# A change to a kernel

A Trainium2 kernel in raw Bass. Each change is traced through the code before it is run; then its result is given, and at the end why.

## The inputs

From the reference program:

~~~python
D_MODEL = 1024
BATCH = 1
SEQ = 256
DEPTH = 2
N_MEM = 256
HEAD_DIM = 64
SWA_HEADS = 8
SWA_KV_HEADS = 2
SWA_GROUP = SWA_HEADS // SWA_KV_HEADS
WINDOW = 128
SB_HEADS = 8
SB_BLOCK = 128
HGRN_HEAD_DIM = 128
HGRN_HEADS = D_MODEL // HGRN_HEAD_DIM
HGRN_CHUNK = 32
XA_HEADS = 4
XA_HEAD_DIM = D_MODEL // XA_HEADS
D_FF = 128 * ((8 * D_MODEL // 3 + 127) // 128)
CONV_WIDTH = 3
ROPE_THETA = 10000.0
EPS = 1e-6
N_EVEN = (DEPTH + 1) // 2
N_ODD = DEPTH // 2
SWA_Q_W = SWA_HEADS * HEAD_DIM
SWA_KV_W = SWA_KV_HEADS * HEAD_DIM
SB_W = SB_HEADS * HEAD_DIM
AB_IN = SWA_Q_W + 2 * SWA_KV_W + 3 * SB_W
AB_OUT = SWA_Q_W + SB_W
N_MIXERS = 2
POOL_WINDOWS = (2, 4, 8, 16)
POOL_GROUPS = len(POOL_WINDOWS)
POOL_GROUP_DIM = D_MODEL // POOL_GROUPS
N_HEADS = 16
N_KV_GROUPS = 4
HEADS_PER_GROUP = N_HEADS // N_KV_GROUPS
HEAD_DIM_2 = D_MODEL // N_HEADS
Q_DIM = N_HEADS * HEAD_DIM_2
KV_DIM = N_KV_GROUPS * HEAD_DIM_2
N_BRANCHES = 3
CMP_STRIDE = 16
CMP_BLOCK = 2 * CMP_STRIDE
def setup_inputs(seed=0):
    out = dict(first_inputs(seed))
    for name, value in second_inputs(seed + 1).items():
        if name != "x":
            out[name + "_2"] = value
    return out
def setup_inputs(seed=0):
    import zlib
    import numpy as np
    out = dict(_drawn_inputs(seed))
    spreads = {}
    factors = {'norm_cross': 8.0,
     'norm_mem': 5.31,
     'swa_q_norm': 5.954,
     'swa_k_norm': 7.579,
     'hgrn_o_norm': 3.441,
     'xa_q_norm': 8.0,
     'xa_k_norm': 7.681,
     'nsa_pe_k_2': 23.017,
     'nsa_pe_v_2': 3.737,
     'swa_sinks': 8.0}
    for name, (base, spread) in spreads.items():
        noise = np.random.default_rng([zlib.crc32(name.encode()), seed]).standard_normal(out[name].shape)
        drawn = base * np.exp(spread * noise) if base else spread * noise
        out[name] = __import__('jax').numpy.asarray(drawn.astype(out[name].dtype))
    for name, factor in factors.items():
        out[name] = (out[name] * factor).astype(out[name].dtype)
    return out
~~~

## The kernel

This version passes the check below. Parts that the changes do not touch are left out, as marked.

~~~python
from contextlib import ExitStack
import concourse.bass as bass
import numpy as np
from concourse import mybir
F32 = mybir.dt.float32
F32R = mybir.dt.float32r
I32 = mybir.dt.int32
U32 = mybir.dt.uint32
ALU = mybir.AluOpType
ACT = mybir.ActivationFunctionType
AX = mybir.AxisListType.X
P = 128
T = 256
D = 1024
NB = D // P
BLK = T
SLOT = 16 * P
QUARTERS = 4
BANKS = 3
RAWS = 6
DEPTH = 4
# ... lines 22 to 61 left out
PHASES, PER_EXPERT, SLOTS = plan()
ARENA = 53184
FIRST = SLOTS - 8 * PER_EXPERT
# ... lines 65 to 84 left out
def build(nc, stream, x_in, mem_in, pos_in, params, consts, stage_consts, w1_in, out):
    ctx = ExitStack()
    with ctx:
# ... lines 88 to 98 left out
        def sem(name):
            return ctx.enter_context(nc.semaphore(name))
# ... lines 101 to 108 left out
        hf = sb("hf", NB * BLK)
        rstd = sb("rstd", BLK)
# ... lines 111 to 128 left out
        ps = ctx.enter_context(nc.psum_tensor("ps", [P, 8, 512], F32))
        assert used[0] <= nc.sbuf_base, (used[0], nc.sbuf_base)
        def C(name, a=0, n=None):
            at, size = CONST[name]
            return const[:, at + a:at + (size if n is None else a + n)]
        def R(name, a=0, n=1):
            return par[:, PARAM[name][0] + a:PARAM[name][0] + a + n]
        def W(block, n=1):
            return work[:, block * BLK:(block + n) * BLK]
        def Wc(col, n):
            return work[:, col:col + n]
        def xb(b, n=1):
            return x[:, b * BLK:(b + n) * BLK]
# ... lines 142 to 149 left out
        banks_drained = sem("banks_drained")
# ... lines 151 to 153 left out
        acc_drained = sem("acc_drained")
        dve_step = sem("dve_step")
# ... lines 156 to 169 left out
        squares_ready = sem("squares_ready")
        squares_folded = sem("squares_folded")
        x_folded = sem("x_folded")
        key_squares_folded = sem("key_squares_folded")
        sums_ready = sem("sums_ready")
        rstd_ready = sem("rstd_ready")
# ... lines 176 to 182 stand in the diff
        pool_added = sem("pool_added")
        pool_first = sem("pool_first")
# ... lines 185 to 302 left out
        def past_last(e, part, s):
            return e == EXPERTS - 1 and part == 1 and s + DEPTH >= PHASES["moe_down1"].n
        slot_weight = lambda e: small[:, 480 + e:481 + e]
        FEW_GATE = 48 * BLK
        SWA_U, XA_U, NSA_U = 0, (4, 6), 8
# ... lines 308 to 313 stand in the diff
        NSA_SLOTS = (4, 5, 0, 1, 2, 3, 6, 8, 7, 9)
# ... lines 315 to 347 left out
        HI_AT = {0: 0, 2: 1, 3: 2, 4: 3, "hg": 4, 6: 5, 7: 6, "pool": 7, "ln0": 8, "ln1": 9}
        SCALED_AT = {2: 0, 3: 1, "hg": 2, 6: 3, 7: 4, "ln": 5}
        HG_RSTD = 448
# ... lines 351 to 457 left out
        def _(pool):
            def split_lo(g, e=0, odd=0):
                pool.wait_ge(hi_ready, e * PER_EXPERT + (g + 1))
                nc.gpsimd.tensor_tensor(wlo[g % RAWS][:, :], raw[g % RAWS][:, :], whi[hi_at(g, odd)][:, :].bitcast(F32),
                                        ALU.subtract).then_inc(lo_ready[g % RAWS], 1)
# ... lines 463 to 475 left out
        def _(act):
            chain = [0]
            def link(ins):
                chain[0] += 1
                ins.then_inc(act_step, 1)
                act.wait_ge(act_step, chain[0])
            def split_hi(g, e=0, odd=0):
                act.wait_ge(raw_loaded[g % RAWS], e * (16 * PER_EXPERT // RAWS) + 16 * (g // RAWS + 1))
                if g >= DEPTH:
                    act.wait_ge(slot_used, e * PER_EXPERT + (g - DEPTH + 1))
                nc.scalar.activation(whi[hi_at(g, odd)][:, :], raw[g % RAWS][:, :], ACT.Copy).then_inc(hi_ready, 1)
            def split_phase(name, then=None):
                ph = PHASES[name]
                for s in range(ph.n):
                    split_hi(ph.g + s + DEPTH)
                    if then is not None and s in then:
                        then[s]()
            def load_log_exp():
                act.preload_act_table_set("natural_log_exp_and_others")
            def norm_act(n, count, eps):
                act.wait_ge(sums_ready, n + 1)
                link(nc.scalar.activation(rstd[:, :], ps[:, 7, 0:BLK], ACT.Ln, scale=1.0 / count, bias=eps_ap(eps)))
                nc.scalar.activation(rstd[:, :], rstd[:, :], ACT.Exp, scale=-0.5).then_inc(rstd_ready, 1)
            def round_quarter(c, src):
                nc.scalar.activation(hh[:, c * 512:(c + 1) * 512], src[:, c * 512:(c + 1) * 512], ACT.Copy).then_inc(hi_done, 1)
            def rms_act(n):
                norm_act(n, D, 1e-6)
                for c in range(QUARTERS):
                    act.wait_ge(norm_scaled, QUARTERS * SCALED_AT[n] + c + 1)
                    round_quarter(c, hf)
            def round_gained(c, at):
                for b in (2 * c, 2 * c + 1):
                    ins = nc.scalar.activation(hh[:, b * BLK:(b + 1) * BLK], xb(b), ACT.Copy, scale=R("norm_mix", at + b))
# ... lines 509 to 520 stand in the diff
                    ins.then_inc(done, 1)
                for c in range(QUARTERS):
                    act.wait_ge(norm_scaled, QUARTERS * (SCALED_AT["ln"] + i) + c + 1)
                    if last:
# ... lines 525 to 536 stand in the diff
                act.wait_ge(negmax_ready, u + 1)
                probs, s0 = PROBS[u % 3], STATS[u % 3]
                if kind == "swa":
                    nc.scalar.activation(small[:, s0 + 12:s0 + 16], small[:, s0 + 8:s0 + 12], ACT.Exp)
                for h in range(4):
                    ins = nc.scalar.activation(probs[:, h * 256:h * 256 + nk], scores[:, h],
                                               ACT.Exp, scale=1.0 if kind == "nsa" else score_scale(kind), bias=small[:, s0 + h:s0 + h + 1],
# ... lines 544 to 563 left out
            def ffn_act(layer, conv, before_last=None):
                for i in range(4):
                    ph = PHASES[f"ffn{layer}_{i}"]
                    if ph.kind == "down":
# ... lines 568 to 573 stand in the diff
                        if conv:
                            gate = Wc(512 * ((ph.g + s) % BANKS), BLK)
                            act.wait_ge(banks_drained, ph.e + s + 1)
                            nc.scalar.activation(gate, gate, ACT.Silu).then_inc(gate_act, 1)
                        else:
                            silu_gate(ph, s)
                        split_hi(ph.g + s + DEPTH)
                    if i == 2:
                        load_log_exp()
# ... lines 583 to 589 left out
            def xa_act(layer, before):
# ... lines 591 to 594 left out
                def mem_squares():
                    act.wait_ge(mem_loaded, 16 * (layer + 1))
                    for c in range(QUARTERS):
                        nc.scalar.activation(hf[:, c * 512:(c + 1) * 512], W(24 + 2 * c, 2), ACT.Square).then_inc(squares_ready, 1)
                mem_squares()
                split_phase(before, {1: lambda: norm_act(layer * 4 + 1, D, 1e-6)})
                def key_squares():
                    act.wait_ge(banks_drained, kv.e + 4)
                    nc.scalar.activation(W(32, 8), W(0, 8), ACT.Square).then_inc(xa_key_squares, 1)
                def head_rstd_of(n, block, bank, banks_read):
# ... lines 605 to 607 left out
                    nc.scalar.activation(r, r, ACT.Exp, scale=-0.5).then_inc(xa_rstd, 1)
# ... lines 609 to 690 left out
            def log_decays():
# ... lines 692 to 694 left out
                for h in range(8):
                    ins = nc.scalar.activation(HG_D[0][:, h * BLK:(h + 1) * BLK], W(8 + h), ACT.Ln,
                                               scale=small[:, 440 + h:441 + h], bias=small[:, 432 + h:433 + h])
# ... lines 698 to 708 left out
            for s in range(hg.n):
                if s in (9, 11):
# ... lines 711 to 714 left out
                    for tt in range(2):
                        nc.scalar.activation(hg_values[:, tt * 1024 + pair * 512:tt * 1024 + (pair + 1) * 512],
                                             ps[:, value_banks("hg_in", pair)[tt], :], ACT.Copy,
                                             scale=small[:, HG_RSTD + tt:HG_RSTD + tt + 1]).then_inc(banks_drained, 1)
# ... lines 719 to 736 left out
            def out_squares(c):
                act.wait_ge(hg_o, c + 1)
                nc.scalar.activation(hf[:, c * 512:(c + 1) * 512], ps[:, c, :], ACT.Square).then_inc(hg_osq, 1)
            def out_log(c):
                act.wait_ge(hg_osum, c + 1)
                nc.scalar.activation(W(8 + 2 * c, 2), ps[:, 4 + c, :], ACT.Ln, scale=1.0 / 128, bias=C("eps6")).then_inc(hg_ln, 1)
            def out_rstd(c):
                act.wait_ge(hg_ln, c + 1)
                nc.scalar.activation(W(8 + 2 * c, 2), W(8 + 2 * c, 2), ACT.Exp, scale=-0.5).then_inc(hg_orstd, 1)
# ... lines 746 to 768 left out
            ffn_act(1, True)
            for g in range(QUARTERS):
                act.wait_ge(acc_drained, QUARTERS + g + 1)
                nc.scalar.activation(pool_sums(1)[:, 2 * g:2 * g + 2, POOL_PAD:POOL_PAD + 1], xb(2 * g, 2).rearrange("p (b t) -> p b t", b=2)[:, :, 0:1],
                                     ACT.Copy).then_inc(pool_first, 1)
            for g in range(QUARTERS):
# ... lines 775 to 786 stand in the diff
            def cmp_hidden_silu():
# ... lines 788 to 793 left out
            def cmp_exponentials():
                act.wait_ge(cmp_shifted, 1)
                rows = CMP_P.rearrange("p (a c) -> p a c", c=32)[:, :, 0:NCMP]
                nc.scalar.activation(rows, rows, ACT.Exp).then_inc(cmp_exp, 1)
            def cmp_probs_kept():
                act.wait_ge(cmp_turned, 1)
# ... lines 800 to 807 stand in the diff
            act.wait_ge(top2_diff, 1)
            nc.scalar.activation(small[:, 504:506], small[:, 504:506], ACT.Exp).then_inc(top2_exp, 1)
# ... lines 810 to 812 left out
            def few_keep_y(e):
                act.wait_ge(slot_used, e * PER_EXPERT + (FIRST + PER_EXPERT))
                at_least(act, spread_out, e * 2)
                nc.scalar.activation(FEW_Y_HI, banks(3), ACT.Identity, scale=slot_weight(e)).then_inc(y_hi, 1)
# ... lines 817 to 848 left out
            with act.Else():
                def expert(e, odd):
                    for part in range(2):
                        gu, down = PHASES[f"moe_gu{part}"], PHASES[f"moe_down{part}"]
                        for s in range(gu.n):
# ... lines 854 to 857 left out
                            split_hi(gu.g + s + DEPTH, e, odd)
                        for s in range(down.n):
# ... lines 860 to 865 stand in the diff
            mm = nc.tensor.matmul
# ... lines 867 to 874 left out
            def keep_warm(bank, n):
                for _ in range(n):
                    mm(ps[:, bank, 0:BLK], zero[:, :], zero[:, :].unsqueeze(1).to_broadcast([P, 2, P]), start=True, stop=True)
            def proj_slot(ph, s, e=0, h=None, odd=0, idle=0, norm=None, first=0, src=None):
# ... lines 879 to 883 left out
                if norm is not None:
                    keep_warm(bank, 6)
                    pe.wait_ge(rstd_ready, norm + 1)
                keep_warm(bank, idle)
                waits = h is not None and s == first
# ... lines 889 to 914 left out
            def proj_pe(name, h, then=None, idle=0, norm=None):
                ph = PHASES[name]
                for s in range(ph.n):
                    if name in VALUES and 0 <= s - VALUES[name] < VALUE_SLOTS[name]:
                        value_slot(name, s)
                    else:
                        proj_slot(ph, s, h=h, idle=0 if s else idle, norm=None if s else norm)
                    if then is not None and s in then:
                        then[s]()
# ... lines 924 to 948 left out
            def acc_zero(start, stop):
                for b in range(4):
# ... lines 951 to 962 stand in the diff
            def two_part_norm_pe(n, k):
                pe.wait_ge(squares_folded, k)
                for b in range(2):
                    mm(ps[:, 7, 0:BLK], C("ones"), hf[:, b * BLK:(b + 1) * BLK], start=(b == 0), stop=False)
                pe.wait_ge(squares_ready, QUARTERS * (n + 1))
# ... lines 968 to 988 stand in the diff
                    ph = PHASES[f"ffn{layer}_{i}"]
                    if ph.kind == "gu":
                        for s in range(ph.n):
                            first = i == 0 and s == 0
                            proj_slot(ph, s, h=h if i == 0 else None, idle=idle if first else 0, norm=norm if first else None)
                        a0 = ph.a
                    else:
                        if i == 1:
                            acc_zero(True, False)
                        for s in range(ph.n):
                            if i == 3 and s == ph.n - 1:
                                down_last(ph, s, a0)
                            else:
                                down_slot(ph, s, a0)
            def turn(dst, src):
                return nc.tensor.transpose(dst, src, ident)
            def softmax_pe(kind, u0, o0, q_at, k_at, v_at, cmp=None, between=None):
                us = units(kind)
                branches = 2 if kind == "nsa" else 1
                for step in range(len(us) + 4):
                    if step < len(us):
# ... lines 1010 to 1015 left out
                        if kind == "nsa" and step == 1:
                            pe.wait_ge(banks_drained, PHASES["nsa_in"].e + PHASES["nsa_in"].n)
# ... lines 1018 to 1272 left out
            for g in range(4):
                keep_warm(7, 0 if g else 20)
                pe.wait_ge(h_ready, QUARTERS * 12 + g + 1)
                for b in range(2):
                    for c in range(2):
                        w = slice(((g * 2 + b) * 2 + c) * P, ((g * 2 + b) * 2 + c + 1) * P)
                        m = slice((2 * g + c) * BLK, (2 * g + c + 1) * BLK)
# ... lines 1280 to 1288 stand in the diff
                pe.wait_ge(x_ready, QUARTERS * 2)
                for tt in range(2):
# ... lines 1291 to 1294 left out
            def group_copies():
# ... lines 1296 to 1301 left out
            def half_turn(n, p):
                pe.wait_ge(banks_drained, e_nsa + p + 1)
                if n >= 4:
                    pe.wait_ge(nsa_roped, n - 3)
                for b in range(2):
                    last = mm(ps[:, ROPE_BANK[n], b * 256:(b + 1) * 256], C("rot"), W(ROPED[n] + b), start=True, stop=True)
                last.then_inc(rope_rot, 1)
            def hidden_layers():
# ... lines 1310 to 1323 left out
            def compressed_half_turn():
                half_turn(3, 5)
                pe.wait_ge(cmp_kv_copied, 1)
                mm(ps[:, 7, 352:412], C("rot"), small[:, 288:348], start=True, stop=True).then_inc(cmp_rot, 1)
# ... lines 1328 to 1338 left out
            def compressed_turns():
                half_turn(5, 7)
                pe.wait_ge(cmp_probs, 1)
# ... lines 1342 to 1348 stand in the diff
            pe.wait_ge(mask_rounded, 2)
# ... lines 1350 to 1356 left out
            def nsa_compressed(g, h, qt):
                tile, rows = 4 * qt + 2 * (h % 2) + h // 2, slice(32 * g, 32 * g + NCMP)
                return rstd[rows, 0:64], CMP_PT[rows, tile * P:(tile + 1) * P]
            softmax_pe("nsa", NSA_U, NSA_O,
                       lambda g, h, qt: W(2 * g + h // 2)[64 * (h % 2):64 * (h % 2) + 64, qt * P:(qt + 1) * P],
                       nsa_key,
# ... lines 1363 to 1369 stand in the diff
                if b % 2 == 0:
# ... lines 1371 to 1448 left out
            def few_expert(e):
                pe.wait_ge(gathered, e + 1)
                for part in range(2):
# ... lines 1452 to 1466 left out
                    for s in range(down.n):
# ... lines 1468 to 1477 left out
                        if part == 1 and e % 2 and e < EXPERTS - 1 and s in (0, 2):
                            if s == 0:
                                pe.wait_ge(y_added, e * 2 + 1)
# ... lines 1481 to 1489 stand in the diff
                pe.wait_ge(x_tokens_lo, 2)
# ... lines 1491 to 1494 left out
                keep_warm(7, 22)
# ... lines 1496 to 1502 stand in the diff
                for n in range(4):
                    last = mm(ps[:, n, :], C("ones"), Wc(n * 512, 512), start=True, stop=True)
# ... lines 1505 to 1525 left out
                def expert(e, odd):
                    for part in range(2):
# ... lines 1528 to 1530 left out
                        for s in range(down.n):
# ... lines 1532 to 1538 stand in the diff
            V = nc.vector
            def step(ins):
                chain[0] = chain[0] + 1
                ins.then_inc(order[0], 1)
            def sync():
                dve.wait_ge(order[0], chain[0])
            def link(ins):
                step(ins)
                sync()
            def split_lo(g, e=0, odd=0):
                dve.wait_ge(hi_ready, e * PER_EXPERT + (g + 1))
                V.tensor_tensor(wlo[g % RAWS][:, :], raw[g % RAWS][:, :], whi[hi_at(g, odd)][:, :].bitcast(F32),
                                ALU.subtract).then_inc(lo_ready[g % RAWS], 1)
# ... lines 1552 to 1554 left out
            def proj_scaled(name, n, then=None):
                ph = PHASES[name]
                for s in range(ph.n):
                    split_lo(ph.g + s + AHEAD)
                    if s == 0:
                        dve.wait_ge(rstd_ready, n + 1)
# ... lines 1561 to 1571 left out
            def proj_add(name, alpha=1.0, square=None, then=None):
                ph = PHASES[name]
                for s in range(ph.n):
# ... lines 1575 to 1577 left out
                    if square is not None:
                        dve.wait_ge(banks_drained, ph.e + s + 1)
                        squares(x[:, :], s)
                        if s in (1, 2):
                            dve.wait_ge(squares_ready, QUARTERS * square + s + 1)
                            if s == 1:
                                step(fold_into(0, 512))
                            else:
                                sync()
                                fold_into(0, 1024).then_inc(squares_folded, 1)
# ... lines 1588 to 1590 left out
            def xs(s):
                return x[:, s * 512:s * 512 + 512]
            def q4(t, c):
                return t[:, c * 512:(c + 1) * 512]
            def squares(src, c):
                V.tensor_tensor(q4(hf, c), q4(src, c), q4(src, c), ALU.mult).then_inc(squares_ready, 1)
            def fold_into(a, b, width=512):
                return V.tensor_tensor(hf[:, a:a + width], hf[:, a:a + width], hf[:, b:b + width], ALU.add)
            def fold_squares(n):
                dve.wait_ge(squares_ready, QUARTERS * (n + 1))
                step(fold_into(0, 512))
# ... lines 1602 to 1611 stand in the diff
            def staged(*stages):
                done = {}
                for t in range(QUARTERS + len(stages) - 1):
                    for j, stage_of in enumerate(stages):
                        c = t - j
                        if 0 <= c < QUARTERS:
                            if j:
                                dve.wait_ge(order[0], done[j - 1, c])
# ... lines 1620 to 1623 left out
            def to_lo(src):
                return lambda c: V.tensor_tensor(q4(hl, c), q4(src, c), q4(hh, c).bitcast(F32), ALU.subtract).then_inc(h_ready, 1)
# ... lines 1626 to 1629 left out
            def low_gained(n, c, at):
                dve.wait_ge(hi_done, QUARTERS * HI_AT[n] + c + 1)
# ... lines 1632 to 1638 left out
            def rms_norm(n, src, gain, at):
                dve.wait_ge(rstd_ready, n + 1)
                for c in range(QUARTERS + 1):
                    if c < QUARTERS:
                        for b in (2 * c, 2 * c + 1):
                            ins = V.scalar_tensor_tensor(out=hf[:, b * BLK:(b + 1) * BLK], in0=src[:, b * BLK:(b + 1) * BLK],
                                                         scalar=R(gain, at + b), in1=rstd[:, :], op0=ALU.mult, op1=ALU.mult)
                        ins.then_inc(norm_scaled, 1)
# ... lines 1647 to 1675 stand in the diff
                s0 = STATS[u % 3]
                dve.wait_ge(scores_ready, u + 1)
# ... lines 1678 to 1684 left out
                V.tensor_tensor(small[:, s0 + 8:s0 + 12], small[:, s0:s0 + 4], R("sinks", 4 * g, 4), ALU.add).then_inc(negmax_ready, 1)
# ... lines 1686 to 1729 left out
            def evacuate(blocks, col, outputs, width=P):
                b0, n = blocks
                view = lambda t: t[:, :].rearrange("p (b c) -> p b c", b=NB)[:, b0:b0 + n, col:col + width]
                src = outputs[:, 0:n * width].rearrange("p (b c) -> p b c", b=n)
                link(V.tensor_copy(view(hh), src))
                V.tensor_tensor(view(hl), src, view(hh).bitcast(F32), ALU.subtract).then_inc(o_drained, 1)
            def conv_ffn(layer, l, alpha, after=None):
                conv = l is not None
# ... lines 1738 to 1780 left out
                for c in range(QUARTERS):
# ... lines 1782 to 1785 left out
                    if after is not None and c == QUARTERS - 1:
                        after(0)
                    V.scalar_tensor_tensor(out=xs(c), in0=xs(c), scalar=alpha, in1=ps[:, 3 + c, :], op0=ALU.mult,
                                           op1=ALU.add).then_inc(acc_drained, 1)
# ... lines 1790 to 1798 stand in the diff
                dve.wait_ge(acc_drained, QUARTERS * (layer + 1))
            def split_act(s, f):
                at = slice(s * BLK, (s + 1) * BLK)
                link(V.tensor_copy(ahi[:, at], f))
                V.tensor_tensor(alo[:, at], f, ahi[:, at].bitcast(F32), ALU.subtract).then_inc(act_ready, 1)
            def xa(layer, before):
                mem, kv, u0 = W(24, 8), PHASES[f"kv{layer}"], XA_U[layer]
                out = PHASES[before]
                def mem_halves():
                    mem_to_hi = lambda c: step(V.tensor_copy(alo[:, c * 512:(c + 1) * 512], q4(mem, c)))
                    lo_at = lambda c: alo[:, 2048 + c * 512:2560 + c * 512] if c < 3 else ahi[:, 2048:2560]
                    mem_to_lo = lambda c: V.tensor_tensor(lo_at(c), q4(mem, c), alo[:, c * 512:(c + 1) * 512].bitcast(F32),
                                                          ALU.subtract).then_inc(h_ready, 1)
                    sync()
                    staged(mem_to_hi, mem_to_lo)
                def mem_norm():
                    dve.wait_ge(rstd_ready, layer * 4 + 2)
# ... lines 1816 to 1818 left out
                for s in range(out.n):
# ... lines 1820 to 1822 left out
                    drain(out, s, lambda bank, s: V.scalar_tensor_tensor(out=xs(s), in0=xs(s), scalar=1.0, in1=ps[:, bank, :],
# ... lines 1824 to 2123 left out
            def mixed(g):
                V.scalar_tensor_tensor(out=r3(q4(hf, g), 2), in0=own(sums[(g + 1) % 2], g)[:, :, pad:], scalar=1.0 / (2 << g), in1=own(xp, g),
                                       op0=ALU.mult, op1=ALU.subtract).then_inc(pool_mixed, 1)
            def low(g):
                dve.wait_ge(hi_done, QUARTERS * HI_AT["pool"] + g + 1)
                low_quarter(g, hf)
            staged(double(0), double(1), double(2), double(3), shorter, mixed, low)
            for g in range(4):
# ... lines 2132 to 2136 left out
                for c in (2 * g, 2 * g + 1):
                    ins = V.scalar_tensor_tensor(out=xb(c), in0=ps[:, c // 2, (c % 2) * BLK:(c % 2 + 1) * BLK],
                                                 scalar=R("pool_scale", c), in1=xb(c), op0=ALU.mult, op1=ALU.add)
                ins.then_inc(pool_added if g < 3 else banks_drained, 1)
# ... lines 2141 to 2153 stand in the diff
                    lanes = Wc(CMP_COLS[br], 8 * CMP_LANE).rearrange("p (j c) -> p j c", c=CMP_LANE)
                    step(V.tensor_copy(lanes[:, :, 64:66], R(pe_name, 0, 16).rearrange("p (n j) -> p j n", n=2)))
# ... lines 2156 to 2177 left out
            def cmp_rope():
                dve.wait_ge(cmp_rot, 1)
                dve.wait_ge(cmp_kv_copied, 1)
                rope(small[:, 288:348], ps[:, 7, 352:412], 4, C("cend_cos"), C("cend_sin"), small[:, 348:408]).then_inc(cmp_roped, 1)
            def cmp_softmax():
# ... lines 2183 to 2193 left out
                V.tensor_tensor(rows, rows, wide(small[:, 512:544]), ALU.subtract).then_inc(cmp_shifted, 1)
# ... lines 2195 to 2238 left out
            softmax_dve("nsa", NSA_U, NSA_O, lambda g: (2 * g, 2))
            attention_whole(NSA_O + 8)
# ... lines 2241 to 2251 stand in the diff
            for tt in range(2):
                step(V.max(small[:, 464 + 8 * tt:472 + 8 * tt], small[:, 448 + 8 * tt:456 + 8 * tt]))
# ... lines 2254 to 2256 left out
            V.tensor_tensor(small[:, 504:506], small[:, 465:474:8], small[:, 464:473:8], ALU.subtract).then_inc(top2_diff, 1)
# ... lines 2258 to 2266 left out
            def tokens_low(tt):
                cols = slice(tt * 1024, (tt + 1) * 1024)
                dve.wait_ge(x_tokens, tt + 1)
                V.tensor_tensor(FEW_TOK_LO[:, cols], banks(3 + 2 * tt), FEW_TOK_HI[:, cols].bitcast(F32), ALU.subtract).then_inc(x_tokens_lo, 1)
            def expert_weights():
# ... lines 2272 to 2281 left out
                V.tensor_tensor(small[:, 576:592], small[:, 576:592], small[:, 592:608], ALU.add).then_inc(routed, 1)
# ... lines 2283 to 2291 left out
            with dve.If(few_flag(dve)):
# ... lines 2293 to 2374 left out
                for c in range(QUARTERS):
                    dve.wait_ge(spread_out, 2 * EXPERTS - 1 + c // 2)
                    V.tensor_tensor(xs(c), xs(c), ps[:, (5, 6, 3, 4)[c], :], ALU.add).then_inc(acc_drained, 1)
            with dve.Else():
# ... lines 2379 to 2410 left out
                for c in range(QUARTERS):
                    V.scalar_tensor_tensor(out=xs(c), in0=xs(c), scalar=ALPHA, in1=ps[:, 3 + c, :], op0=ALU.mult,
# ... lines 2413 to 2418 stand in the diff
    k, n = m.shape
# ... lines 2420 to 2523 left out
~~~

## The check

Each version is built for the chip and then run in the instruction-level simulator with its race detector on. The run must end, and the outputs must be finite and agree with the reference within bounds. A version can fail by a data race, a semaphore race, a deadlock, NaN or inf, wrong values, a read of memory that it has not written, or a refusal by the build. The simulator fills memory that was never written with NaN and refuses most reads of bytes that still belong to an earlier tile.

## Change 1, to the kernel above

~~~diff
--- before.py
+++ after.py
@@ -176,7 +176,8 @@
         mean_ready = sem("mean_ready")
         norm_scaled = sem("norm_scaled")
         hi_done = sem("hi_done")
-        ln_centred = sem("ln_centred")
+        mean_squared = sem("mean_squared")
+        variance_ready = sem("variance_ready")
         x_ready = sem("x_ready")
         h_ready = sem("h_ready")
         pool_ps = sem("pool_ps")
@@ -308,6 +309,7 @@
         SWA_O, SB_O, XA_O, NSA_O = 0, 4, (8, 10), 12
         PROBS = [Wc(10752, 1024), Wc(11776, 1024), hf[:, 0:1024]]
         MEAN_BANK = (4, 0, 3, 0)
+        FOLDED_X = (W(34, 2), W(9, 2), W(9, 2), W(0, 2))
         STATS = (0, 32, 576)
         PT = [probs_t[:, 1024 * i:1024 * (i + 1)] for i in range(2)]
         AB_SLOTS = (0, 1, 2, 3, 5, 4, 6, 7, 8)
@@ -509,12 +511,16 @@
                 ins.then_inc(hi_done, 1)
             def x_squares(c):
                 nc.scalar.activation(hf[:, c * 512:(c + 1) * 512], x[:, c * 512:(c + 1) * 512], ACT.Square).then_inc(squares_ready, 1)
-            def layer_norm_act(i):
+            def square_final(i, c, done, count):
+                act.wait_ge(done, count)
+                nc.scalar.activation(hf[:, c * 512:(c + 1) * 512], x[:, c * 512:(c + 1) * 512], ACT.Square).then_inc(squares_ready, 1)
+            def layer_norm_act(i, beside=None):
                 last = i >= 2
-                for c in range(QUARTERS):
-                    act.wait_ge(ln_centred, QUARTERS * i + c + 1)
-                    nc.scalar.activation(hf[:, c * 512:(c + 1) * 512], x[:, c * 512:(c + 1) * 512], ACT.Square).then_inc(squares_ready, 1)
-                norm_act(8 + i, D, 1e-5)
+                act.wait_ge(mean_ready, i + 1)
+                nc.scalar.activation(rstd[:, :], ps[:, MEAN_BANK[i], 0:BLK], ACT.Square, scale=1.0 / D).then_inc(mean_squared, 1)
+                act.wait_ge(variance_ready, i + 1)
+                link(nc.scalar.activation(rstd[:, :], rstd[:, :], ACT.Ln))
+                nc.scalar.activation(rstd[:, :], rstd[:, :], ACT.Exp, scale=-0.5).then_inc(rstd_ready, 1)
                 def with_bias(c, to, done):
                     for b in (2 * c, 2 * c + 1):
                         ins = nc.scalar.activation(to[:, b * BLK:(b + 1) * BLK], xb(b), ACT.Identity, bias=R("ln_b", 8 * i + b))
@@ -525,12 +531,15 @@
                         with_bias(c, x, x_ready)
                     else:
                         with_bias(c, hh, hi_done)
+                if beside is not None:
+                    split_hi(beside)
                 if not last:
                     for c in range(QUARTERS):
                         act.wait_ge(h_ready, QUARTERS * (13 + i) + c + 1)
                         with_bias(c, x, x_ready)
             def eps_ap(eps):
-                return C("eps6") if eps == 1e-6 else C("eps5")
+                assert eps == 1e-6
+                return C("eps6")
             def load_exp():
                 act.preload_act_table_set("exp_and_others")
             def exponentials(kind, u, nk, scores):
@@ -568,6 +577,8 @@
                         for s in range(ph.n):
                             if before_last is not None and i == 3 and s == ph.n - 1:
                                 before_last()
+                                if not conv:
+                                    continue
                             split_hi(ph.g + s + DEPTH)
                         continue
                     for s in range(ph.n):
@@ -775,12 +786,16 @@
                 act.wait_ge(pool_mixed, g + 1)
                 round_quarter(g, hf)
                 nc.scalar.activation(x[:, g * 512:(g + 1) * 512], x[:, g * 512:(g + 1) * 512], ACT.Copy, scale=ALPHA).then_inc(pool_scaled, 1)
-            split_phase("pool")
-            layer_norm_act(0)
+            for c in range(QUARTERS):
+                square_final(0, c, pool_added if c < 3 else banks_drained, c + 1 if c < 3 else PHASES["pool"].e + 1)
+            layer_norm_act(0, beside=PHASES["pool"].g + DEPTH)
             act.dma_start(stage[:, :], stage_consts[STAGE["nsa"]]).then_inc(stage_loaded, 16)
             act.dma_start(Wc(8192, 4480), w1_in).then_inc(w1_loaded, 16)
-            ffn_act(2, False)
-            layer_norm_act(1)
+            def ffn_squares():
+                for c in range(QUARTERS):
+                    square_final(1, c, acc_drained, QUARTERS * 2 + c + 1)
+            ffn_act(2, False, ffn_squares)
+            layer_norm_act(1, beside=PHASES["nsa_in"].g - 1 + DEPTH)
             def branch_gates():
                 act.wait_ge(gates_ps, 1)
                 nc.scalar.activation(small[:, 64:160], ps[:, 7, 0:96], ACT.Sigmoid).then_inc(gates_ready, 1)
@@ -800,8 +815,12 @@
                 nc.scalar.activation(CMP_PT, banks(5), ACT.Copy).then_inc(cmp_ready, 1)
             split_phase("nsa_in", {2: branch_gates, 4: cmp_hidden_silu, 7: cmp_exponentials, 8: cmp_probs_kept})
             softmax_act("nsa", NSA_U)
-            split_phase("nsa_out")
-            layer_norm_act(2)
+            nsa_out = PHASES["nsa_out"]
+            for c in range(QUARTERS):
+                if c < QUARTERS - 1:
+                    split_hi(nsa_out.g + c + DEPTH)
+                square_final(2, c, banks_drained, nsa_out.e + c + 1)
+            layer_norm_act(2, beside=FIRST - 1 + DEPTH)
             for tt in range(2):
                 act.wait_ge(x_turned, tt + 1)
                 nc.scalar.activation(FEW_TOK_HI[:, tt * 1024:(tt + 1) * 1024], banks(3 + 2 * tt), ACT.Copy).then_inc(x_tokens, 1)
@@ -860,6 +879,8 @@
                             split_hi(down.g + s + DEPTH, e, odd)
                 expert_pairs(act, expert)
             load_log_exp()
+            for c in range(QUARTERS):
+                square_final(3, c, acc_drained, QUARTERS * 3 + c + 1)
             layer_norm_act(3)
         @block.tensor
         def _(pe):
@@ -951,12 +972,6 @@
                     last = mm(ps[:, 3 + b, :], zero[:, :], zero[:, :].unsqueeze(1).to_broadcast([P, 4, P]), start=start, stop=stop,
                               skip_group_check=True)
                 return last
-            def sums_pe(src, bank, wait):
-                for b in range(NB):
-                    if b % 2 == 0:
-                        wait(b // 2)
-                    last = mm(ps[:, bank, 0:BLK], C("ones"), src[:, b * BLK:(b + 1) * BLK], start=(b == 0), stop=(b == NB - 1))
-                return last
             def folded_norm_pe(k):
                 pe.wait_ge(squares_folded, k)
                 mm(ps[:, 7, 0:BLK], C("ones"), hf[:, 0:BLK], start=True, stop=True).then_inc(sums_ready, 1)
@@ -968,21 +983,30 @@
                 for b in range(2):
                     last = mm(ps[:, 7, 0:BLK], C("ones"), hf[:, (6 + b) * BLK:(7 + b) * BLK], start=False, stop=(b == 1))
                 last.then_inc(sums_ready, 1)
-            def folded_mean_pe(i, k, rest):
-                pe.wait_ge(x_folded, k)
+            def ones_sum(bank, src, start, stop):
                 for b in range(2):
-                    mm(ps[:, MEAN_BANK[i], 0:BLK], C("ones"), hf[:, b * BLK:(b + 1) * BLK], start=(b == 0), stop=False)
-                for c, ready in rest:
-                    ready()
-                    for b in (2 * c, 2 * c + 1):
-                        last = mm(ps[:, MEAN_BANK[i], 0:BLK], C("ones"), xb(b), start=False, stop=(b == NB - 1))
-                last.then_inc(mean_ready, 1)
-            def norm_pe(n):
-                sums_pe(hf, 7, lambda c: pe.wait_ge(squares_ready, QUARTERS * n + c + 1)).then_inc(sums_ready, 1)
-            def layer_norm_pe(i, mean, idle):
-                mean()
-                keep_warm(7, idle)
-                norm_pe(8 + i)
+                    last = mm(ps[:, bank, 0:BLK], C("ones"), src[:, b * BLK:(b + 1) * BLK], start=start and b == 0, stop=stop and b == 1)
+                return last
+            def moments_pe(i, done, count):
+                pe.wait_ge(x_folded, i + 1)
+                ones_sum(MEAN_BANK[i], FOLDED_X[i], True, False)
+                pe.wait_ge(done, count)
+                ones_sum(MEAN_BANK[i], xb(6, 2), False, True).then_inc(mean_ready, 1)
+                pe.wait_ge(squares_ready, QUARTERS * (9 + i))
+                ones_sum(7, hf[:, 6 * BLK:8 * BLK], True, False)
+                pe.wait_ge(squares_folded, 9 + i)
+                ones_sum(7, hf[:, 0:2 * BLK], False, True).then_inc(sums_ready, 1)
+            def last_moments_pe():
+                for c in range(2):
+                    pe.wait_ge(acc_drained, QUARTERS * 3 + c + 1)
+                    ones_sum(MEAN_BANK[3], xb(2 * c, 2), c == 0, False)
+                for c in range(2):
+                    pe.wait_ge(squares_ready, QUARTERS * 11 + c + 1)
+                    ones_sum(7, hf[:, 512 * c:512 * (c + 1)], c == 0, False)
+                pe.wait_ge(x_folded, 4)
+                ones_sum(MEAN_BANK[3], FOLDED_X[3], False, True).then_inc(mean_ready, 1)
+                pe.wait_ge(squares_folded, 12)
+                ones_sum(7, hf[:, 1024:1536], False, True).then_inc(sums_ready, 1)
             def ffn_pe(layer, h, norm, idle):
                 at_least(pe, acc_drained, QUARTERS * layer)
                 for i in range(4):
@@ -1280,9 +1304,9 @@
                         last = split_mm(ps[:, g, b * BLK:(b + 1) * BLK], hi[:, w], lo[:, w], hh[:, m], hl[:, m],
                                         c == 0, c == 1)
                 last.then_inc(pool_ps if g < 3 else slot_used, 1)
-            layer_norm_pe(0, lambda: folded_mean_pe(0, 1, [(3, lambda: pe.wait_ge(banks_drained, PHASES["pool"].e + 1))]), 12)
-            ffn_pe(2, 14, norm=8, idle=22)
-            layer_norm_pe(1, lambda: folded_mean_pe(1, 2, [(3, lambda: pe.wait_ge(acc_drained, QUARTERS * 3))]), 12)
+            moments_pe(0, banks_drained, PHASES["pool"].e + 1)
+            ffn_pe(2, 14, norm=8, idle=16)
+            moments_pe(1, acc_drained, QUARTERS * 3)
             e_nsa = PHASES["nsa_in"].e
             def branch_gates():
                 pe.wait_ge(w1_loaded, 16)
@@ -1342,7 +1366,7 @@
                 for n in range(8):
                     last = turn(ps[:, 5 + n // 4, (n % 4) * P:(n % 4 + 1) * P], CMP_P[:, n * P:(n + 1) * P])
                 last.then_inc(cmp_turned, 1)
-            proj_pe("nsa_in", 15, idle=22, norm=9, then={1: branch_gates, 2: group_copies, 3: hidden_layers, 4: lambda: half_turn(1, 3),
+            proj_pe("nsa_in", 15, idle=16, norm=9, then={1: branch_gates, 2: group_copies, 3: hidden_layers, 4: lambda: half_turn(1, 3),
                                                          5: compressed, 6: compressed_half_turn, 7: compressed_scores,
                                                          8: compressed_turns})
             pe.wait_ge(nsa_roped, 6)
@@ -1363,7 +1387,7 @@
                        lambda g, h, kt, br: Wc(24 * BLK + 512 * br + kt * 256 + g * 64, 64),
                        cmp=nsa_compressed)
             proj_pe("nsa_out", 16)
-            layer_norm_pe(2, lambda: folded_mean_pe(2, 3, [(3, lambda: pe.wait_ge(banks_drained, PHASES["nsa_out"].e + 4))]), 12)
+            moments_pe(2, banks_drained, PHASES["nsa_out"].e + 4)
             pe.wait_ge(rstd_ready, 11)
             keep_warm(7, 14)
             for b in range(NB):
@@ -1481,9 +1505,6 @@
                             else:
                                 pe.wait_ge(gather_kept, e + 2)
                             few_gather((e + 1) // 2, s // 2, 5)
-            def last_norm_pe():
-                layer_norm_pe(3, lambda: sums_pe(x, MEAN_BANK[3], lambda c: pe.wait_ge(acc_drained, QUARTERS * 3 + c + 1)).then_inc(mean_ready, 1),
-                              12)
             with pe.If(few_flag(pe)):
                 pe.wait_ge(places_built, 1)
                 pe.wait_ge(x_tokens, 2)
@@ -1496,7 +1517,7 @@
                 pe.wait_ge(y_kept, EXPERTS)
                 few_spread(EXPERTS - 1, 0, 5)
                 few_spread(EXPERTS - 1, 1, 3)
-                last_norm_pe()
+                last_moments_pe()
             with pe.Else():
                 pe.wait_ge(x_tokens, 2)
                 pe.wait_ge(cw_diag, 1)
@@ -1532,7 +1553,7 @@
                             down_slot(down, s, gu.a, e, odd)
                 expert_pairs(pe, expert)
                 acc_zero(False, True).then_inc(acc_ready, 1)
-                last_norm_pe()
+                last_moments_pe()
         @block.vector
         def _(dve):
             chain, order = [0], [dve_step]
@@ -1602,10 +1623,10 @@
                 link(fold_into(1024, 1536))
                 link(fold_into(0, 1024))
                 fold_into(0, 256, BLK).then_inc(squares_folded, 1)
-            def fold_x(c):
+            def fold_x(i, c):
                 if c == 1:
-                    return V.tensor_tensor(q4(hf, 0), xs(0), xs(1), ALU.add)
-                return V.tensor_tensor(q4(hf, 0), q4(hf, 0), xs(c), ALU.add)
+                    return V.tensor_tensor(FOLDED_X[i], xs(0), xs(1), ALU.add)
+                return V.tensor_tensor(FOLDED_X[i], FOLDED_X[i], xs(c), ALU.add)
             def all_squares(src):
                 for c in range(QUARTERS):
                     squares(src, c)
@@ -1647,29 +1668,43 @@
                     if c:
                         dve.wait_ge(hi_done, QUARTERS * HI_AT[n] + c)
                         low_quarter(c - 1, hf)
+            def fold_final_squares(i):
+                dve.wait_ge(squares_ready, QUARTERS * (8 + i) + 3)
+                link(fold_into(0, 512))
+                fold_into(0, 1024).then_inc(squares_folded, 1)
             def layer_norm(i, g_at, last=False, beside=None):
+                def centre(c):
+                    for b in (2 * c, 2 * c + 1):
+                        step(V.scalar_tensor_tensor(out=xb(b), in0=ps[:, MEAN_BANK[i], 0:BLK], scalar=-1.0 / D, in1=xb(b),
+                                                    op0=ALU.mult, op1=ALU.add))
                 dve.wait_ge(mean_ready, i + 1)
-                for c in range(QUARTERS):
-                    for b in (2 * c, 2 * c + 1):
-                        ins = V.scalar_tensor_tensor(out=xb(b), in0=ps[:, MEAN_BANK[i], 0:BLK], scalar=-1.0 / D, in1=xb(b),
-                                                     op0=ALU.mult, op1=ALU.add)
-                    ins.then_inc(ln_centred, 1)
-                if beside is not None:
-                    split_lo(beside)
+                dve.wait_ge(squares_ready, QUARTERS * (9 + i))
+                centre(0)
+                centre(1)
+                dve.wait_ge(sums_ready, 9 + i)
+                dve.wait_ge(mean_squared, i + 1)
+                link(V.scalar_tensor_tensor(out=rstd[:, :], in0=ps[:, 7, 0:BLK], scalar=1.0 / D, in1=rstd[:, :],
+                                            op0=ALU.mult, op1=ALU.subtract))
+                V.tensor_scalar(rstd[:, :], rstd[:, :], 0.0, 1e-5, ALU.max, ALU.add).then_inc(variance_ready, 1)
+                centre(2)
+                centre(3)
+                sync()
                 dve.wait_ge(rstd_ready, 9 + i)
-                for c in range(QUARTERS + 2):
+                for c in range(QUARTERS + 1):
                     if c < QUARTERS:
                         for b in (2 * c, 2 * c + 1):
                             ins = V.scalar_tensor_tensor(out=xb(b), in0=xb(b), scalar=R("ln_g", g_at + b), in1=rstd[:, :],
                                                          op0=ALU.mult, op1=ALU.mult)
                         ins.then_inc(norm_scaled, 1)
-                    if c >= 2 and not last:
-                        dve.wait_ge(hi_done, QUARTERS * HI_AT[f"ln{i}"] + c - 1)
-                        for b in (2 * c - 4, 2 * c - 3):
+                    if c and not last:
+                        dve.wait_ge(hi_done, QUARTERS * HI_AT[f"ln{i}"] + c)
+                        for b in (2 * c - 2, 2 * c - 1):
                             cols = slice(b * BLK, (b + 1) * BLK)
                             ins = V.scalar_tensor_tensor(out=hl[:, cols], in0=xb(b), scalar=R("ln_b", 8 * i + b), in1=hh[:, cols].bitcast(F32),
                                                          op0=ALU.add, op1=ALU.subtract)
                         ins.then_inc(h_ready, 1)
+                if beside is not None:
+                    split_lo(beside)
                 if last:
                     dve.wait_ge(x_ready, QUARTERS * (i + 1))
             def maxima(kind, u, g, scores):
@@ -1790,9 +1825,9 @@
                     if not conv and c in (1, 2):
                         dve.wait_ge(acc_drained, QUARTERS * layer + c + 1)
                         if c == 1:
-                            link(fold_x(1))
+                            link(fold_x(1, 1))
                         else:
-                            fold_x(2).then_inc(x_folded, 1)
+                            fold_x(1, 2).then_inc(x_folded, 1)
                 if after is not None:
                     for c in range(1, QUARTERS):
                         after(c)
@@ -2141,13 +2176,15 @@
                 if g in (1, 2):
                     dve.wait_ge(pool_added, g + 1)
                 if g == 1:
-                    link(fold_x(1))
+                    link(fold_x(0, 1))
                 if g == 2:
-                    fold_x(2).then_inc(x_folded, 1)
+                    fold_x(0, 2).then_inc(x_folded, 1)
             dve.wait_ge(pool_added, 3)
+            fold_final_squares(0)
             dve.wait_ge(banks_drained, PHASES["pool"].e + 1)
             layer_norm(0, 0, beside=PHASES["pool"].g + AHEAD)
             conv_ffn(2, None, ALPHA)
+            fold_final_squares(1)
             layer_norm(1, 8, beside=PHASES["nsa_in"].g - 1 + AHEAD)
             def cmp_bias_columns():
                 for br, pe_name in enumerate(("pe_k", "pe_v")):
@@ -2241,11 +2278,12 @@
             def nsa_fold(c):
                 dve.wait_ge(banks_drained, PHASES["nsa_out"].e + c + 1)
                 if c == 1:
-                    link(fold_x(1))
+                    link(fold_x(2, 1))
                 else:
-                    fold_x(2).then_inc(x_folded, 1)
+                    fold_x(2, 2).then_inc(x_folded, 1)
             dve.wait_ge(x_ready, QUARTERS * 2)
             proj_add("nsa_out", ALPHA, then={1: lambda: nsa_fold(1), 2: lambda: nsa_fold(2)})
+            fold_final_squares(2)
             layer_norm(2, 16, last=True, beside=FIRST + AHEAD)
             dve.wait_ge(logits_ps, 1)
             link(V.tensor_copy(small[:, 448:464], ps[:, 1, 0:16]))
@@ -2413,6 +2451,9 @@
                                            op1=ALU.add).then_inc(acc_drained, 1)
             dve.wait_ge(acc_drained, QUARTERS * 4)
             chain[0], order[0] = 0, last_step
+            V.tensor_tensor(FOLDED_X[3], xs(2), xs(3), ALU.add).then_inc(x_folded, 1)
+            dve.wait_ge(squares_ready, QUARTERS * 12)
+            fold_into(1024, 1536).then_inc(squares_folded, 1)
             layer_norm(3, 24, last=True)
 SINK_ORDER = [0, 2, 1, 3, 4, 6, 5, 7]
 def _block_slots(m):
~~~

### Trace

1. Hunks in order.
- Semaphore `ln_centred` goes; `mean_squared` and `variance_ready` come.
- `FOLDED_X` names work columns 8704..9215, 2304..2815 (twice) and 0..511.
- ACT gains `square_final`. `layer_norm_act` now squares the mean from `MEAN_BANK` (4, 0, 3, 0) into `rstd`, waits for the variance, takes Ln and Exp, and issues one weight split late (`beside`).
- `eps_ap` keeps only 1e-6. `ffn_act` skips the last split when not `conv`.
- ACT callers for pool, ffn2, nsa_out and the last norm square x before the norm.
- PE: `sums_pe`, `folded_mean_pe`, `norm_pe` and `layer_norm_pe` become `moments_pe` and `last_moments_pe`; idle counts go from 22 to 16.
- DVE: `fold_x` writes `FOLDED_X`; `fold_final_squares` is new; `layer_norm` forms E[x²]−mean² and centres beside it; folds are added before norm 3.

2. Does every removed wait have a replacement? `ln_centred` had one printed waiter, in ACT, and that is deleted with its increments. Every caller of `layer_norm_pe` printed is replaced, both `last_norm_pe()` calls included. Nothing printed still uses an old name.

3. Counts. Norms 0..7 give 32 `squares_ready`. Norm i adds four, so `QUARTERS * (9 + i)` is 36, 40, 44, 48. `fold_final_squares(0)` waits for 35, which is three quarters. `squares_folded` must stand at 8 before norm 0; the prior producers are partly left out, but the numbering of `sums_ready` and `rstd_ready` also places eight norms first, and the removed unfolded helper is not called for them. `x_folded` gives 1, 2, 3, and the new fold makes 4, which `last_moments_pe` waits for. `SCALED_AT["ln"]`, `HI_AT` and 13+i for `h_ready` are unaltered.

4. Arithmetic. The square with `scale=1.0 / D` gives mean². DVE then computes `ps[:, 7]`·(1/D) − `rstd`, clamps with max 0 and adds 1e-5. Ln and Exp(−0.5) give the reciprocal root. The first two operations are joined by `link`; `variance_ready` is attached to the third. ACT's Ln waits for it, and Ln to Exp is linked. `in0` is the only PSUM tensor input, so the operand rule of one PSUM input holds.

5. Do the sums cover x once? For i=0..2, `FOLDED_X` holds quarters 0+1+2 and `xb(6, 2)` is quarter 3. Bank 7 gets hf 1536..2047 with start, then hf 0..511 after two folds, with stop. For i=3, quarters 0 and 1 come directly and 2+3 folded; hf 1024..1535 holds squares of 2+3. Each bank has its own group, so the interleaving in `last_moments_pe` clears no other group's bits.

6. x: can centring overwrite x before its readers end? `centre(0)` waits for `mean_ready` and all four squares. PE reads x before `mean_ready`, and the folds were awaited by PE. ACT's squares are covered by `squares_ready`. Centred x is read after `sync()`, which covers all eight `step` increments. At c=1 the low half reads quarter 0 after `hi_done` reaches one more, and in norms 0 and 1, the ones with a low half, ACT overwrites x only after `h_ready`.

7. hf: can ACT's squares overwrite the pool's mixed data? Quarter 0 goes low(0) → `h_ready` → PE → `pool_ps` → DVE → `pool_added` 1 → ACT. Quarter 3 goes through `banks_drained`. Both ACT's rounding and DVE's subtraction precede, since `low` waits for `hi_done`. In nsa, PROBS[2] readers on PE precede nsa_out. In the few path, `square_final(3, 0, …)` may start after `spread_out` 2E−1, while `few_spread(EXPERTS - 1, 1, 3)` still runs; whether that matmul reads hf is in lines left out.

8. `FOLDED_X` bytes. W(34,2) lies inside `Wc(8192, 4480)`, the destination of the `w1_in` DMA. That DMA is issued on ACT after `layer_norm_act(0)`, whose first wait is `mean_ready`, after PE read the fold. W(9,2) avoids the printed gate columns 0..1279. After ffn2 and nsa_out, later writers follow DVE or PE past the mean. W(0,2) at the end follows `acc_drained` 16, behind all expert work.

9. Deadlock over the moved splits? In nsa_out, ACT splits g+4, squares 0, splits g+5, squares 1, splits g+6, squares 2, then squares 3. DVE's drain 3 needs the low half g+3+AHEAD. With AHEAD 4 that is g+7, withheld until `beside`, a cycle. But AHEAD 4 would have hung the old kernel too: `split_lo(FIRST + AHEAD)` would await FIRST+4, while ACT had stopped at FIRST+3 inside the norm. So AHEAD is at most 3 and g+6 suffices. In ffn2 the withheld index is `nsa_in.g - 1 + DEPTH`, exactly the `beside` one. DVE's own `beside` follows its scaling loop, so ACT is never held by it.

10. Bank 7 and the mean bank against PE. After `moments_pe(2)`, `keep_warm(7, 14)` follows `rstd_ready` 11, after DVE read bank 7. For nsa_in, `keep_warm(bank, 6)` runs before the wait for `rstd_ready` 10, while DVE still centres from bank 0. If slot 0 of nsa_in used bank 0 this would be a write against a read. The bank choice and `plan()` are left out. A count from printed dimensions (9, 4, 16, 33, probably 12, 4, 16, 33, 1, 33, modulo `BANKS`) gives 2, assuming the slot number picks the bank, so a clash is not shown.

11. Mean bank between ACT and DVE. ACT issues `Square` on `ps[:, MEAN_BANK[i], 0:BLK]` after `mean_ready`; DVE's `centre(0)` reads the same 256 columns after `mean_ready` and ACT's last square. No wait orders the two reads: `mean_squared` is awaited only after `centre(1)`. The Trainium skill's PSUM page says ScalarE and VectorE reads of one bank and quadrant at once collide on the chip. So this is a real chip hazard. Neither access writes, so no value depends on their order; the check named here is a simulator race detector, and whether it counts two reads as a bank conflict is not shown.

12. Weighing. Counts, sums, x, hf and the splits close on printed lines. Three doubts remain: the read-read overlap, the warm-up bank and the few-path use of hf. The first is the riskiest new access; the values it reads are fixed by `act.wait_ge(mean_ready, i + 1)` and `dve.wait_ge(mean_ready, i + 1)`. The forecast is a pass, with a bank conflict as the main alternative.

Verdict before the run: it passes the check (chance of passing: 62 in 100).

### Result

The version failed with a data race.

~~~text
PsumBankConflict: PSUM bank conflict (core 0): DVE READ(ps) and the earlier Activation READ(ps) both use PSUM bank 4, partitions 0-31, and nothing orders them: the earlier instruction is Activation instruction #387 and engine DVE is only synchronized with Activation instructions through #386.
Prior Instruction I-2048 : ACT Activation wait:S[mean_ready]>=1 out=[dt.float32@rstd_71_set:[[256, 128], [1, 256]]] in=[dt.float32@ps_set+2048:[[4096, 128], [1, 256]], 0, 0.0009765625, 0] func=ActivationFunctionType.Square  update:S[mean_squared]++1
Current Instruction I-26847 : DVE TensorScalarPtr wait:S[squares_ready]>=36 out=[dt.float32@x_65_set:[[2048, 128], [1, 256]]] in=[dt.float32@ps_set+2048:[[4096, 128], [1, 256]], -0.0009765625, dt.float32@x_65_set:[[2048, 128], [1, 256]]] op0=AluOpType.mult reverse0=False op1=AluOpType.add reverse1=False apply_transpose=False is_tensor_scalar_addr=False is_scalar_tensor_tensor=True is_tensor_tensor_scan=False negate_second_output=False  update:S[dve_step]++1
~~~

## Trying a fix

Step 11 found this: the earlier Activation read, #387, is the mean `Square` on bank 4; the DVE read is the first `centre(0)` operation, whose `squares_ready>=36` proves only #386. Awaiting `mean_squared` before any centring orders both reads, for all four norms.

~~~diff
--- before.py
+++ after.py
@@ -1680,8 +1680,8 @@
                 dve.wait_ge(mean_ready, i + 1)
                 dve.wait_ge(squares_ready, QUARTERS * (9 + i))
+                dve.wait_ge(mean_squared, i + 1)
                 centre(0)
                 centre(1)
                 dve.wait_ge(sums_ready, 9 + i)
-                dve.wait_ge(mean_squared, i + 1)
                 link(V.scalar_tensor_tensor(out=rstd[:, :], in0=ps[:, 7, 0:BLK], scalar=1.0 / D, in1=rstd[:, :],
                                             op0=ALU.mult, op1=ALU.subtract))
~~~

`mean_squared` is attached to the ACT bank read itself, so `centre(0)` now starts after it. ACT's `Square` waits only for PE's `mean_ready`, not for centring, so the move adds no cycle and no count changes. Remaining risks are faults the first one hid: the nsa_in warm-up bank against mean bank 0, and the few-path use of `hf`; both rest on left-out lines. A pass is likelier than not. Chance of passing: 76 in 100.

The patched version failed with a data race.

~~~text
PsumBankConflict: PSUM bank conflict (core 0): PE WRITE(ps) and the earlier Activation READ(ps) both use PSUM bank 0, partitions 0-31, and nothing orders them: the earlier instruction is Activation instruction #467 and engine PE is only synchronized with Activation instructions through #466. Two engines may not access one 2048-byte PSUM bank within the same 32-partition quadrant at the same time, reads included and whether or not their bytes overlap (here partitions 0-127 on Activation and 0-127 on PE): the bank is one single-ported RAM per partition and the hardware does not arbitrate. On trn2 the NEFF runs to completion and NRT reports TRAINIUM_NC_ERROR_TYPE_PSUM_COLLISION (NRT_EXEC_COMPLETED_WITH_ERR, code 1004), a colliding read can return corrupted data and a colliding Activation or DVE write is mostly dropped; measured for every pairing of a PE write, an Activation read or write and a DVE read or write in one block, clean across quadrants and across banks. Order the two with a semaphore wait, or put them on different banks. (neuron-cc's scheduler fences such pairs, in a pass co
~~~

### A second try, on top of the first

The first fault is gone; one that it hid now shows, so the first cause stands. The message names a PE write and Activation read #467 on bank 0, with PE synchronized through #466; its end is cut. That read is likely norm 1's mean `Square`, since `MEAN_BANK[1]` is 0 and the four squares awaited before `ones_sum(7, ...)` precede it. After `moments_pe(1)`, nsa_in slot 0 runs `keep_warm(bank, 6)` before awaiting `rstd_ready`, likely in bank 0; step 10's count missed this. The change removed the old PE waits that followed centring. A wait for `rstd_ready` would still leave `centre(2)` and `centre(3)` exposed. The mean needs another bank: 4 is drained before `x_folded` 2, and norm 0 already uses it before a projection.

~~~diff
--- before.py
+++ after.py
@@ -309,5 +309,5 @@
         SWA_O, SB_O, XA_O, NSA_O = 0, 4, (8, 10), 12
         PROBS = [Wc(10752, 1024), Wc(11776, 1024), hf[:, 0:1024]]
-        MEAN_BANK = (4, 0, 3, 0)
+        MEAN_BANK = (4, 4, 3, 0)
         FOLDED_X = (W(34, 2), W(9, 2), W(9, 2), W(0, 2))
         STATS = (0, 32, 576)
~~~

Warm-up in a projection bank can no longer meet norm 1's reads. PE writes bank 4 only after `x_folded` 2, which follows the drains of accumulator quarters 0 to 2, banks 3 to 5. Slot 0's real matmuls await the rounded halves, after all centring, so later nsa_in users of bank 4 are likely ordered too. No count changes. Left-out early bank users and the few-path use of `hf` remain the risks. Chance of passing: 80 in 100.

The patched version passed the check.

The run confirms both edits on the simulator; the patched version was not run on a chip. They cure both orders and give up the overlap of ACT's mean square with `centre(0)` and `centre(1)`. That slot 0 of nsa_in warms bank 0 rested on left-out lines; the pass after the bank alone changed bears it out. "The change removed the old PE waits" is inexact: the wait for `squares_ready` stays, but its increments no longer follow centring.

## Why change 1 failed

The rule, from the Trainium skill's PSUM page, is that two engines may not touch one bank and quadrant together, reads against reads included, and different columns do not help. It decides both faults.

Before the change, DVE was the only printed reader of the mean bank, and ACT's `norm_act` read only bank 7. PE could not warm the next projection's bank early either: its wait for the last `squares_ready` followed ACT's squares, and those waited for `ln_centred`. So all centring reads came first. With the squares taken before centring, that wait protects no mean read.

The second rule follows: a bank that the next phase warms before its own waits must have no reader left from the mean. Bank 4 fits norm 1 if PE next writes it only after all centring; that use rests on left-out lines, and the pass agrees with it.

A chip would be harmed if the accesses overlap: the page reports the collision error, and mostly wrong data for the colliding reads. This kernel's timing there is not known.

The trace in hindsight. Step 11 found the exact pair and the missing order, then left it as "whether it counts two reads as a bank conflict is not shown". The check counts a data race as a failure, and the page names ScalarE-read with VectorE-read as a collision; an unordered pair of that kind should have been forecast as the likely failure.

Its sentence "no value depends on their order" is false on the chip, where colliding readers mostly get wrong data. Step 12 repeats it, closing the access with two waits on `mean_ready`, which release both engines instead of ordering them.

Step 10 saw the right danger and dismissed it on a slot count that rested on "probably". The second run reports a PE write in bank 0, which fits that warm-up and not the count of 2. The step also named only DVE's reads, while the message names ACT's. And `centre(2)` and `centre(3)` come after `variance_ready`, so even the wait for `rstd_ready` 10 would not order PE behind them. The patched version takes norm 1's mean out of bank 0.

Step 4 miscounts the variance instructions, without effect on the result. DVE issues two: `link` joins the `scalar_tensor_tensor`, which multiplies and subtracts, to the `tensor_scalar`, which clamps and adds. `variance_ready` is attached to that second one, and there is no third.

To carry over. When a change gives a second engine a read of a PSUM bank, find the wait that orders it against every other engine's access there, reads included, and warm-up writes of the next phase too. Two engines released by the same semaphore are not ordered with each other.
